# A change to a kernel

A Trainium2 kernel in raw Bass. Each change is traced through the code before it is run; then its result is given, and at the end why.

## The inputs

From the reference program:

~~~python
D_MODEL = 1024
BATCH = 1
SEQ = 512
DEPTH = 1
N_HEADS = 16
HEAD_DIM = 64
N_KV_GROUPS = 4
HEADS_PER_GROUP = N_HEADS // N_KV_GROUPS
CMP_BLOCK = 32
CMP_STRIDE = 16
CMP_HIDDEN = 256
SEL_BLOCK = 64
N_SELECT = 16
WINDOW = 512
NSA_Q_BLOCK = 64
FORCE = 1e4
CONV_DIM = D_MODEL
CONV_WIDTH = 3
N_MEM = 256
MEM_HEADS = 4
MEM_HEAD_DIM = D_MODEL // MEM_HEADS
REL_BUCKETS = 32
REL_MAX_DIST = 128
D_FF = 2816
EPS = 1e-6
NEG = -1e30
NSA_WIDTH = N_HEADS * HEAD_DIM
KV_WIDTH = N_KV_GROUPS * HEAD_DIM
MEM_WIDTH = MEM_HEADS * MEM_HEAD_DIM
IN_SPLITS = (NSA_WIDTH, 6 * KV_WIDTH, 3 * N_HEADS, 3 * CONV_DIM, MEM_WIDTH, 3 * D_MODEL)
IN_WIDTH = NSA_WIDTH + 6 * KV_WIDTH + 3 * N_HEADS + 3 * CONV_DIM + MEM_WIDTH + 3 * D_MODEL
DEPTH_2 = 2
HEAD_DIM_2 = D_MODEL // N_HEADS
HD = N_HEADS * HEAD_DIM_2
D_FF_2 = ((8 * D_MODEL + 3 * 256 - 1) // (3 * 256)) * 256
PLE_DIM = 256
BLOCK_Q = 128
N_A = DEPTH_2 // 2
N_B = DEPTH_2 - N_A
_drawn_inputs = setup_inputs
def setup_inputs(seed=0):
    out = dict(first_inputs(seed))
    for name, value in second_inputs(seed + 1).items():
        if name != "x":
            out[name + "_2"] = value
    return out
def setup_inputs(seed=0):
    import zlib
    import numpy as np
    out = dict(_drawn_inputs(seed))
    spreads = {}
    factors = {'q_norm_g': 8.0,
     'k_norm_g': 8.0,
     'cmp_pe_k': 8.0,
     'cmp_pe_v': 4.69,
     'conv_b': 5.753,
     'mem_norm_g': 8.0,
     'mem_q_norm_g': 8.0,
     'mem_k_norm_g': 8.0,
     'ffn2_norm_g': 3.076,
     'attn_norm_g_2': 3.402,
     'shared_norm_g_2': 4.027,
     'shared_b_f_2': 5.988,
     'shared_k_norm_g_2': 8.0,
     'fox_q_norm_g_2': 8.0,
     'ple_norm_g_2': 46.756,
     'ffn_norm_g_2': 4.469}
    for name, (base, spread) in spreads.items():
        noise = np.random.default_rng([zlib.crc32(name.encode()), seed]).standard_normal(out[name].shape)
        drawn = base * np.exp(spread * noise) if base else spread * noise
        out[name] = __import__('jax').numpy.asarray(drawn.astype(out[name].dtype))
    for name, factor in factors.items():
        out[name] = (out[name] * factor).astype(out[name].dtype)
    return out
~~~

## The kernel

This version passes the check below. Parts that the changes do not touch are left out, as marked.

~~~python
from contextlib import ExitStack
import concourse.bass as bass
import numpy as np
from concourse import mybir
F32 = mybir.dt.float32
F32R = mybir.dt.float32r
ACT = mybir.ActivationFunctionType
ALU = mybir.AluOpType
AX = mybir.AxisListType
P = 128
D = 1024
S = 512
NCH = D // P
# ... lines 14 to 30 left out
STREAM = [
    ("ffn0_in", 44, K8), ("ffn0_out", 16, K11),
    ("qkv0", 20, K8), ("conv", 32, K8), ("qmem", 8, K8), ("memkv", 16, K8), ("gnsa", 8, K8),
    ("gmem", 8, K8), ("wo0", 8, K8),
    ("ffn1_out", 16, K11),
    ("sb_qkv", 24, K8), ("sb_o", 8, K8),
    ("ffn2_out", 16, K11),
    ("ple0_proj", 2, K8), ("ple0_gate", 8, K8),
    ("fox_q", 8, K8), ("fox_kv", 16, K8), ("fox_o", 8, K8),
    ("ffn3_out", 16, K11),
    ("ple1_proj", 2, K8), ("ple1_gate", 8, K8),
]
def stream_plan():
    first, blocks, place = {}, [], []
    n = {K8: 0, K11: 0}
    for name, units, nk in STREAM:
        first[name] = len(blocks)
        for _ in range(units):
            blocks.append(nk)
            place.append(n[nk])
            n[nk] += 1
    return first, blocks, place
U0, BLOCKS, PLACE = stream_plan()
UNITS = {name: units for name, units, _ in STREAM}
NU = len(BLOCKS)
# ... lines 56 to 62 left out
BEFORE = {1: "wo0", 2: "sb_o", 3: "fox_o"}
RING_START = {0: 0, U0["ffn1_out"]: 0, U0["ffn2_out"]: 3, U0["ffn3_out"]: 1}
# ... lines 65 to 78 left out
LO, HI, LO_USE, PREV_LO, PREV_HI = ring_plan()
# ... lines 80 to 108 left out
UPDATES = ["ffn0_out", "wo0", "ffn1_out", "sb_o", "ffn2_out", "ple0_gate", "fox_o", "ffn3_out", "ple1_gate"]
# ... lines 110 to 140 left out
def build(nc, w8, w11, ws, x_t, mem_t, p_t, vec_d, con_d, wg_d, wf_d, cw1_d, cw2_d, rel_d, hot_d, out_t):
    es = ExitStack()
    with es:
# ... lines 144 to 146 left out
        def sem(name):
            if name not in sems:
                sems[name] = es.enter_context(nc.semaphore(name))
            return sems[name]
# ... lines 151 to 173 left out
        with ExitStack() as ph:
            raw = [sb(f"raw{i}", [P, K11 * P], F32, ph) for i in range(5)]
        w_lo = [sb(f"w_lo{i}", [P, K11 * P], F32R) for i in range(5)]
        w_hi = [sb(f"w_hi{i}", [P, K11 * P], F32R) for i in range(3)]
# ... lines 178 to 310 left out
        def groups(eng, name, per, body, ahead=0, first=0):
            u, n = U0[name], UNITS[name]
            its = n // per
            alone = ahead and (u + n + ahead > NU or BLOCKS[u + n] != BLOCKS[u])
# ... lines 315 to 323 left out
        def steady(eng, body, run=None):
# ... lines 325 to 337 left out
            def wait(self, n):
                self.eng.wait_ge(self.sem, self.off + n)
# ... lines 340 to 367 left out
        tiles = {
# ... lines 369 to 375 left out
            "qmem": [("norm", qm[:, c, :], negmq[:, c % 2:c % 2 + 1], "mean_mem", 2) for c in range(8)],
# ... lines 377 to 390 left out
        for nm, units, nk in STREAM:
# ... lines 392 to 397 left out
        squares0 = {nm: NCH * n for n, nm in enumerate(["ffn0_in", "ffn0_out", "mem", "wo0", "ffn1_out", "sb_o", "ffn2_out",
                                                    "ple0_gate", "fox_o", "ffn3_out"])}
# ... lines 400 to 407 left out
        early_out = {"sb_o": 6, "fox_o": 5}
# ... lines 409 to 411 left out
        def _(eng):
            def load(v):
                nk = BLOCKS[v]
# ... lines 415 to 418 left out
                src = (w8 if nk == K8 else w11)[bass.ds(PLACE[v], 1)]
                eng.dma_start(raw[LO[v]][:, 0:nk * P], src.rearrange("a p n -> p (a n)"))\
                   .then_inc(sem(f"w_raw{LO[v]}"), 16)
# ... lines 422 to 449 left out
            kv0 = U0["fox_kv"]
# ... lines 451 to 502 left out
        def _(eng):
            mm = eng.matmul
            def unit(u, off, dst, hi, lo, nk, start=True, stop=True, kbase=0, w0=0, parts=None, place=None):
                v = u + off
                high, low = w_hi[HI[v]], w_lo[LO[v]]
                eng.wait_ge(sem("w_lo_ready"), v + 1)
                for b in range(nk):
# ... lines 510 to 516 left out
                    last = mm(dst, high[:, w], lo[:, kbase + b], start=False, stop=stop and b == nk - 1)
# ... lines 518 to 799 left out
            def unit_steps(u, dst, hi, lo, parts=None):
                high, low = w_hi[HI[u]], w_lo[LO[u]]
                eng.wait_ge(sem("w_lo_ready"), u + 1)
# ... lines 803 to 916 left out
            def memory_values(left):
# ... lines 918 to 922 left out
                for i in range(NCH):
                    high, low = w_hi[HI[u + i]], w_lo[LO[u + i]]
                    eng.wait_ge(sem("w_lo_ready"), u + i + 1)
# ... lines 926 to 999 left out
            def merged_out():
                u, xb = U0["wo0"], x0["wo0"]
# ... lines 1002 to 1020 left out
            def stick_breaking():
# ... lines 1022 to 1133 left out
                c, uo = NCH - 1, U0["sb_o"]
                def out(k):
                    if k >= 4:
                        eng.wait_ge(sem("x_done"), x0["sb_o"] + k - 3)
                    yield from unit_steps(uo + k, out_bank("sb_o", k)[:, :], o_hi, o_lo, ("out_taken", SINCE["s_out_taken"]))
# ... lines 1139 to 1152 left out
            def forgetting():
                uq, uk, uo = U0["fox_q"], U0["fox_kv"], U0["fox_o"]
# ... lines 1155 to 1269 left out
                def out(k):
                    if k >= 4:
                        eng.wait_ge(sem("x_done"), x0["fox_o"] + k - 3)
                    yield from unit_steps(uo + k, out_bank("fox_o", k)[:, :], b_hi, b_lo, ("out_taken", SINCE["f_out_taken"]))
# ... lines 1274 to 1303 left out
            left = project("qmem", a_hi, a_lo, midway=lambda: mean("mem", NMEM, 7), at=7,
# ... lines 1305 to 1317 left out
        def _(eng):
# ... lines 1319 to 1323 left out
            def split(v):
                nk = BLOCKS[v]
                eng.wait_ge(sem(f"w_raw{LO[v]}"), 16 * (LO_USE[v] + 1))
# ... lines 1327 to 1330 left out
                act(w_hi[HI[v]][:, 0:nk * P], raw[LO[v]][:, 0:nk * P], ACT.Copy).then_inc(sem("w_hi_ready"), 1)
# ... lines 1332 to 1352 left out
            def updated(name, norm=None):
                two, xb = UNITS[name] // NCH, x0[name]
                parts = late_squares if name in ("ffn1_out", "ffn2_out", "ffn3_out") else squares
# ... lines 1356 to 1571 left out
            def project(name, n=S, midway=None):
# ... lines 1573 to 1592 left out
                for t, tile in enumerate(ts):
                    ahead(name, 0, t, 4)
                    if tile[0] == "norm":
# ... lines 1596 to 1598 left out
                        eng.wait_ge(sem("tile_seen"), sq - sq0["qmem"] + 1)
# ... lines 1600 to 1859 left out
            def forgetting():
                uq, uk = U0["fox_q"], U0["fox_kv"]
# ... lines 1862 to 1906 left out
                ahead("fox_kv", 0, 0, 4)
                square(8)
                head_root(8)
                ahead("fox_kv", 0, 1, 4)
                for c in range(NCH):
# ... lines 1912 to 1914 left out
                    if c + 1 < NCH:
                        ahead("fox_kv", 0, 2 * c + 2, 4)
                        square(9 + c)
                        head_root(9 + c)
                    copies(c, (0, 1))
                    copies(c, (2, 3, 4))
                    if c + 1 < NCH:
                        ahead("fox_kv", 0, 2 * c + 3, 4)
                    out_high(c)
            def ple(n):
                name = f"ple{n}"
                def copy(t):
                    if t % 4 == 3:
                        eng.wait_ge(sem("unit_done"), U0[name + "_proj"] + t // 4 + 1)
                    else:
                        eng.wait_ge(sem("proj_done"), 6 * n + 3 * (t // 4) + t % 4 + 1)
                    act(proj[:, t, :], bank[4 + t % 4][:, :], ACT.Copy).then_inc(sem("proj_copied"), 1)
                for t in range(4):
                    copy(t)
                ahead(name + "_proj", 0, 0, 4)
                root(name, b=3)
                for t in range(4, 8):
                    copy(t)
                ahead(name + "_proj", 0, 1, 4)
                if n == 0:
                    eng.wait_ge(sem("wf_in"), 16)
                    act(wf_hi[:, :], wf_raw[:, :], ACT.Copy).then_inc(sem("gate_w_hi"), 1)
                for c in range(NCH):
                    ahead(name + "_gate", 0, c, 4)
                    eng.wait_ge(sem("ple_scaled"), NCH * n + c + 1)
                    act(bank[c % 4][:, :], bank[c % 4][:, :], ACT.Sigmoid).then_inc(sem("sigmoid_done"), 1)
                    if n == 0 and c == NCH - 1:
                        high_parts("attn1_norm", b_hi, S, (c,), split_banks)
                    if n == 0:
                        eng.wait_ge(sem("x_done"), x0["ple0_gate"] + c + 1)
                        if c >= 2:
                            eng.wait_ge(sem("square_added"), squares0["ple0_gate"] + c - 1)
                        act(ple_squares[c % 2][:, :], x[:, c, :], ACT.Square).then_inc(sem("x_squared"), 1)
                    if n == 0 and c < NCH - 1:
                        high_parts("attn1_norm", b_hi, S, (c,), split_banks)
            eng.dma_start(rel[:, :], rel_d).then_inc(sem("rel_in"), 16)
            eng.dma_start(vec[:, :], vec_d).then_inc(sem("vec_in"), 16)
            eng.dma_start(con[:, 0:2 * P], con_d[:, 0:2 * P]).then_inc(sem("const_in"), 16)
            split(0)
            ffn(0)
            eng.wait_ge(sem("const_rest"), 16)
            block_qkv()
            nsa()
            eng.wait_ge(sem("conv_done"), NCH)
            def mem_parts(t):
                if t == 1:
                    eng.wait_ge(sem("mem_in"), 16)
                if t in (1, 2, 3, 4):
                    for k in (2 * t - 2, 2 * t - 1):
                        act(m_hi[:, k, :], memx[:, k, :], ACT.Copy, scale=vcol("mem", k)).then_inc(sem("mem_hi"), 1)
                        if k >= 2:
                            eng.wait_ge(sem("square_added"), squares0["mem"] + k - 1)
                        act(sqtmp[:, k % 2 * NMEM:(k % 2 + 1) * NMEM], memx[:, k, :], ACT.Square)\
                            .then_inc(sem("x_squared"), 1)
                if t == 7:
                    root("mem", NMEM, 7, mem_rstd)
            log_exp_tables()
            project("qmem", midway=mem_parts)
            project("memkv", NMEM)
            memory_values()
            mem_attention()
            gate_tiles("gmem", "tmp_ready", split_base["gmem"], b_hi)
            ffn(1)
            ahead("sb_qkv", 0, 0, 4)
            root("attn0")
            act(mask_r[:, :], cst("below"), ACT.Copy).then_inc(sem("masks"), 1)
            act(ident_r[:, :], ident, ACT.Copy).then_inc(sem("masks"), 1)
            act(tri_r[:, :], cst("neg_tri"), ACT.Copy).then_inc(sem("masks"), 1)
            act(ones_r[:, :], cst("neg_ones"), ACT.Copy).then_inc(sem("masks"), 1)
            stick_breaking()
            ffn(2)
            ple(0)
            forgetting()
            ffn(3)
            ple(1)
        @block.vector
        def _(eng):
# ... lines 1997 to 2002 stand in the diff
                own(eng.scalar_tensor_tensor(out=y, in0=v, scalar=1.5, in1=y, op0=ALU.add, op1=ALU.mult))
            def normalize(name, src, gain, hi, lo, n, used, mean=True, b=4, chunks=range(NCH), late=False, rstd=rstd):
                q = split_base[f"{name}_norm"]
                if mean and not late:
                    wait("rstd_ready", mean_no[name] + 1)
                    refine(rstd[:, 0:n], bank[b][:, 0:n])
                if used:
                    wait("unit_done", used)
                def rest(k):
                    wait("hi_done", q + k + 1)
                    eng.tensor_tensor(lo[:, k, :], tmp[k % 2][:, 0:n], hi[:, k, :].bitcast(F32), ALU.subtract)\
                        .then_inc(sem("lo_done"), 1)
                for k in chunks:
                    wait("lo_done", q + k + 1)
                    if name == "ffn0" and k % 2 == 0:
                        wait(f"x_in{k // 2}", 16)
                    if late:
                        ins = eng.tensor_scalar(tmp[k % 2][:, 0:n], src[:, k, :], vcol(gain, k), None, ALU.mult)
                    else:
                        ins = eng.scalar_tensor_tensor(out=tmp[k % 2][:, 0:n], in0=src[:, k, :], scalar=vcol(gain, k),
                                                       in1=rstd[:, 0:n], op0=ALU.mult, op1=ALU.mult)
                    ins.then_inc(sem("tmp_ready"), 1)
                    if k > chunks[0]:
                        rest(k - 1)
                rest(chunks[-1])
            def scaled(norm, k, parts=tmp):
                wait("lo_done", split_base[f"{norm}_norm"] + k + 1)
                eng.tensor_scalar(parts[k % 2][:, :], x[:, k, :], vcol(norm, k), None, ALU.mult)\
                    .then_inc(sem("tmp_ready"), 1)
            def low(norm, k, hi, lo, parts=tmp):
                wait("hi_done", split_base[f"{norm}_norm"] + k + 1)
                eng.tensor_tensor(lo[:, k, :], parts[k % 2][:, :], hi[:, k, :].bitcast(F32), ALU.subtract)\
                    .then_inc(sem("lo_done"), 1)
            def update(name, factor, norm=None):
                u, xb = U0[name], x0[name]
                two = UNITS[name] // NCH
                late = name in ("ffn1_out", "ffn2_out", "ffn3_out")
                parts = late_squares if late else squares
                own(eng.memset(sqsum[:, :], 0.0))
                for k in range(NCH):
                    wait("unit_done", u + two * (k + 1))
                    if late:
                        own(eng.tensor_tensor(bank[k % 4][:, :], bank[k % 4][:, :], rstd[:, :], ALU.mult))
                    eng.scalar_tensor_tensor(out=x[:, k, :], in0=out_bank(name, k)[:, :], scalar=factor, in1=x[:, k, :],
                                             op0=ALU.mult, op1=ALU.add).then_inc(sem("x_done"), 1)
                    if norm is not None:
                        wait("hi_done", split_base[f"{norm}_norm"] + k + 1)
                        eng.scalar_tensor_tensor(out=a_lo[:, k, :], in0=x[:, k, :], scalar=vcol(norm, k),
                                                 in1=a_hi[:, k, :].bitcast(F32), op0=ALU.mult, op1=ALU.subtract)\
                            .then_inc(sem("lo_done"), 1)
                    wait("x_squared", squares0[name] + k + 1)
                    if k:
                        wait("square_added", squares0[name] + k)
                    eng.tensor_tensor(sqsum[:, :], sqsum[:, :], parts[k % 2][:, :], ALU.add).then_inc(sem("square_added"), 1)
                if norm is not None:
                    eng.sem_inc(sem("tmp_ready"), NCH)
                wait("square_added", squares0[name] + NCH)
                eng.sem_inc(sem("sqsum_done"), 1)
                wait("mean_high", split_means.index(norm) + 1)
                eng.tensor_tensor(sum_lo[:, :], sqsum[:, :], sum_hi[:, :].bitcast(F32), ALU.subtract).then_inc(sem("mean_low"), 1)
            def pairs(f):
                name, q = BEFORE[f], split_base[f"ffn{f}"]
                u, xb, tb, gain = U0[name], x0[name], split_base[f"ffn{f}_parts"], f"ffn{f}"
                def event(n, t):
                    wait(n, pair_no(f, t) + 1)
                def half_a(t):
                    return bank[t % 2][:, 0:256]
                def half_b(t):
                    return bank[2 + t % 2][:, 0:256]
                def half_d(t):
                    return bank[3 - t % 2][:, 256:S]
                def s1(t):
                    event("c_w21", t)
                    if t:
                        wait("c_sum_lo", 3 * pair_no(f, t) - 2)
                    eng.tensor_tensor(bank[5][:, :], bank[4][:, :], u_raw[t % 2][:, S:2 * S], ALU.add).then_inc(sem("c_sum"), 1)
                def s2(t):
                    landed(eng, f, t, "a11")
                    wait("c_sum", 3 * pair_no(f, t) + 1)
                    if t:
# ... lines 2083 to 2101 left out
                def low_sum(k, t):
                    i = slot(f, f"s{k}", t)
                    wait("c_sum_hi", 3 * pair_no(f, t) + k)
                    eng.tensor_tensor(lo_s[i][:, :], bank[4 + k][:, :], hi_s[i][:, :].bitcast(F32), ALU.subtract)\
# ... lines 2106 to 2110 left out
                        own(eng.tensor_tensor(half_d(t), half_d(t), tmp[0][:, 0:256], ALU.add))
                        wait("tmp_ready", q + t)
                        eng.tensor_tensor(act_t[0][:, 0:256], half_d(t), rstd[:, 0:256], ALU.mult).then_inc(sem("c_quarter"), 1)
                    else:
                        wait("lo_done", 2 + tb + 16)
                        eng.tensor_tensor(act_t[0][:, 0:256], half_d(t), tmp[0][:, 0:256], ALU.add)                            .then_inc(sem("c_quarter"), 1)
                def gate(t):
                    product_done(eng, f, 3, t)
                    if t == 0:
                        wait("c_quarter", quarter(f, t, "g1"))
                        eng.tensor_tensor(act_t[0][:, 0:256], act_t[0][:, 0:256], rstd[:, 0:256], ALU.mult)
                    own(eng.tensor_tensor(half_b(t), half_b(t), tmp[0][:, 256:S], ALU.add))
                    eng.tensor_tensor(act_t[0][:, 256:S], half_b(t), rstd[:, 256:S], ALU.mult).then_inc(sem("gate_scaled"), 1)
                def c22(t):
                    if t:
                        wait("tmp_ready", q + t)
                    wait("c_snapshot", 3 * pair_no(f, t) + 3)
                    eng.tensor_tensor(tmp[1][:, 256:S], half_b(t), tmp[1][:, 0:256], ALU.add).then_inc(sem("c_quarter"), 1)
                def hidden(t):
                    wait("silu_done", NF * f + t + 1)
                    product_done(eng, f, 4, t)
                    wait("c_quarter", quarter(f, t, "c22"))
                    eng.scalar_tensor_tensor(out=h_full[:, t, 0:256], in0=act_t[0][:, 0:256], scalar=-1.0, in1=half_a(t),
                                             op0=ALU.mult, op1=ALU.mult)
                    eng.scalar_tensor_tensor(out=h_full[:, t, 256:S], in0=act_t[0][:, 256:S], scalar=-1.0, in1=tmp[1][:, 256:S],
                                             op0=ALU.mult, op1=ALU.mult).then_inc(sem("tmp_ready"), 1)
                def hidden_low(*chunks):
                    for h in chunks:
                        wait("hi_done", q + h + 1)
                        eng.tensor_tensor(h_lo[:, h, :], h_full[:, h, :], h_hi[:, H_PLACE[h], :].bitcast(F32), ALU.subtract)\
                            .then_inc(sem("lo_done"), 1)
                own(eng.memset(sqsum[:, :], 0.0))
                for k in range(NCH):
                    wait("unit_done", u + k + 1)
                    eng.scalar_tensor_tensor(out=x[:, k, :], in0=out_bank(name, k)[:, :], scalar=1.0, in1=x[:, k, :],
                                             op0=ALU.mult, op1=ALU.add).then_inc(sem("x_done"), 1)
                    j = k // 2
                    if k == 1:
                        s1(0)
                        s2(0)
                        s3(0)
                    if k == 2:
                        low_sum(1, 0)
                    if k % 2 == 0:
                        wait("hi_done", tb + 2 * k + 1)
                        if k == 6:
                            s2(1)
                            s3(1)
                        eng.tensor_tensor(t1_full[:, j, :], a_even[:, 0:256], a_even[:, 256:S], ALU.subtract)                            .then_inc(sem("tmp_ready"), 1)
                        eng.tensor_tensor(b1_lo[:, j, :], a_even[:, 0:256], b1_hi[:, j, :].bitcast(F32), ALU.subtract)                            .then_inc(sem("lo_done"), 1)
                    else:
                        wait("x_done", xb + k + 1)
                        if k > 1:
                            wait("lo_done", 2 + tb + 2 * k - 2)
                        own(eng.scalar_tensor_tensor(out=z[:, 0, :], in0=x[:, k, 256:S], scalar=vcol(gain, k),
                                                     in1=t1_full[:, j, :], op0=ALU.mult, op1=ALU.add))
                        eng.scalar_tensor_tensor(out=z[:, 1, :], in0=x[:, k - 1, 0:256], scalar=vcol(gain, k - 1),
                                                 in1=z[:, 0, :], op0=ALU.mult, op1=ALU.subtract)
                        eng.scalar_tensor_tensor(out=z[:, 2, :], in0=x[:, k, 0:256], scalar=vcol(gain, k), in1=z[:, 0, :],
                                                 op0=ALU.mult, op1=ALU.subtract).then_inc(sem("tmp_ready"), 1)
                        wait("hi_done", tb + 2 * k + 1)
                        eng.scalar_tensor_tensor(out=b2_lo[:, j, :], in0=x[:, k, :], scalar=vcol(gain, k),
                                                 in1=b2_hi[:, j, :].bitcast(F32), op0=ALU.mult, op1=ALU.subtract)                            .then_inc(sem("lo_done"), 1)
                    wait("x_squared", squares0[name] + k + 1)
                    if k:
                        wait("square_added", squares0[name] + k)
                    eng.tensor_tensor(sqsum[:, :], sqsum[:, :], squares[k % 2][:, :], ALU.add).then_inc(sem("square_added"), 1)
                    if k == NCH - 1:
                        wait("square_added", squares0[name] + NCH)
                        eng.sem_inc(sem("sqsum_done"), 1)
                    if k == 3:
                        low_sum(2, 0)
                    if k == 4:
                        low_sum(3, 0)
                        s1(1)
                    if k == 5:
                        s4(0)
                    wait("hi_done", tb + 2 * k + 2)
                    if k % 2 == 0:
                        eng.tensor_tensor(t1_lo[:, j, :], t1_full[:, j, :], t1_hi[:, j, :].bitcast(F32), ALU.subtract)                            .then_inc(sem("lo_done"), 1)
# ... lines 2191 to 2196 stand in the diff
                g1(0)
                low_sum(1, 1)
                low_sum(2, 1)
                s4(1)
                low_sum(3, 1)
                c22(0)
                wait("rstd_ready", mean_no[gain] + 1)
                eng.scalar_tensor_tensor(out=sqtmp[:, :], in0=bank[3][:, :], scalar=EPS, in1=rstd[:, :], op0=ALU.add,
                                         op1=ALU.mult).then_inc(sem("mean_seen"), 1)
                wait("mean_seen", f)
                own(eng.scalar_tensor_tensor(out=sqtmp[:, :], in0=sqtmp[:, :], scalar=-0.5, in1=rstd[:, :], op0=ALU.mult,
                                             op1=ALU.mult))
                own(eng.scalar_tensor_tensor(out=rstd[:, :], in0=sqtmp[:, :], scalar=1.5, in1=rstd[:, :], op0=ALU.add,
                                             op1=ALU.mult))
                gate(0)
                s1(2)
                s2(2)
                s3(2)
                for t in range(1, NF - 2):
                    if t > 1:
                        gate(t - 1)
                    s4(t + 1)
                    hidden(t - 1)
                    for k in (1, 2, 3):
                        low_sum(k, t + 1)
                    g1(t)
                    s1(t + 2)
                    s2(t + 2)
                    c22(t)
                    s3(t + 2)
                t = NF - 2
                gate(t - 1)
                s4(t + 1)
                hidden(t - 1)
                for k in (1, 2, 3):
                    low_sum(k, t + 1)
                g1(t)
                c22(t)
                hidden_low(0, 1, 2, 3, 4)
                t = NF - 1
                gate(t - 1)
                hidden(t - 1)
                hidden_low(5, 6, 7)
                hidden_low(8, 9)
                c22(t)
                g1(t)
                hidden_low(10, 11, 12, 13)
                gate(t)
                hidden_low(14, 15, 16, 17)
                hidden(t)
                hidden_low(18, 19, 20, 21)
            def ffn(f, used=None):
                if f == 0:
                    wait("w_hi_ready", 1)
                    eng.tensor_tensor(w_lo[0][:, 0:K8 * P], raw[0][:, 0:K8 * P], w_hi[0][:, 0:K8 * P].bitcast(F32),
                                      ALU.subtract).then_inc(sem("w_lo_ready"), 1)
                    for k in range(NCH):
                        if k == 2:
                            wait("w_hi_ready", 2)
                            eng.tensor_tensor(w_lo[1][:, 0:K8 * P], raw[1][:, 0:K8 * P], w_hi[1][:, 0:K8 * P].bitcast(F32),
                                              ALU.subtract).then_inc(sem("w_lo_ready"), 1)
                        wait("hi_done", k + 1)
                        eng.scalar_tensor_tensor(out=a_lo[:, k, :], in0=x[:, k, :], scalar=vcol("ffn0", k),
                                                 in1=a_hi[:, k, :].bitcast(F32), op0=ALU.mult, op1=ALU.subtract)\
                            .then_inc(sem("lo_done"), 1)
                    eng.sem_inc(sem("tmp_ready"), NCH)
                    wait("table_raw", 1)
                    for h in range(2):
                        eng.tensor_copy(table[:, h * 512:(h + 1) * 512], bank[6 + h][0:NH, :])\
                            .then_inc(sem("table_ready"), 1)
                    total = bank[5][:, :]
                    for c in range(NCH):
                        wait("x_squared", squares0["ffn0_in"] + c + 1)
                        if c == 0:
                            eng.tensor_copy(total, squares[0][:, :]).then_inc(sem("square_added"), 1)
                        else:
                            wait("square_added", squares0["ffn0_in"] + c)
                            eng.tensor_tensor(total if c < NCH - 1 else sqsum[:, :], total, squares[c % 2][:, :], ALU.add)\
                                .then_inc(sem("square_added"), 1)
                    wait("square_added", squares0["ffn0_in"] + NCH)
# ... lines 2277 to 2280 left out
                def body(i):
                    for j in range(2):
# ... lines 2283 to 2294 left out
                        eng.tensor_tensor(col(h_lo, h), tmp[j][:, :], col(h_hi, h).bitcast(F32), ALU.subtract)\
# ... lines 2296 to 2300 left out
                if f >= 2:
                    wait("p_hi_done", f - 1)
                    eng.tensor_tensor(p_lo[:, :, :], p_raw[:, :, :], p_hi[:, :, :].bitcast(F32), ALU.subtract)\
# ... lines 2304 to 2343 left out
            def small_rest(lo, full, hi, count):
                wait("gate_w_hi", count)
                eng.tensor_tensor(lo[:, :], full[:, :], hi[:, :].bitcast(F32), ALU.subtract)\
                    .then_inc(sem("gate_w_split"), 1)
            def block_qkv():
# ... lines 2349 to 2372 left out
                def square_low(g):
                    wait("square_ready", g + 1)
                    eng.tensor_tensor(square_lo, bank[4 + g % 2][:, :], square_hi.bitcast(F32), ALU.subtract)\
# ... lines 2376 to 2437 left out
            def nsa():
# ... lines 2439 to 2477 left out
                def cmp_low(c):
                    wait("n_cadded", c + 1)
                    own(eng.tensor_reduce(low.rearrange("p (i h) -> p i h", h=2), logits, AX.X, ALU.min))
                    eng.tensor_tensor(logits, logits, each(low), ALU.subtract).then_inc(sem("n_cmin"), 1)
# ... lines 2482 to 2586 left out
            def gmem():
# ... lines 2588 to 2591 left out
                def low(c):
                    wait("hi_done", q + c + 1)
                    eng.tensor_tensor(col(b_lo, c), tmp[c % 2][:, :], col(b_hi, c).bitcast(F32), ALU.subtract)\
# ... lines 2595 to 2607 left out
            def stick_breaking():
# ... lines 2609 to 2613 left out
                def query_low(c):
                    wait("s_high", 2 * c + 1)
                    eng.tensor_tensor(sq[:, 1, :], bank[6][:, :], sq[:, 0, :].bitcast(F32), ALU.subtract)\
# ... lines 2617 to 2620 left out
                def key_low(c):
                    wait("s_high", 2 * c + 2)
                    eng.tensor_tensor(sk[:, 1, :], bank[7][:, :], sk[:, 0, :].bitcast(F32), ALU.subtract)\
# ... lines 2624 to 2640 left out
                def soft_low(c, ops, done):
                    for o in ops:
                        at = slice(S * o, S * o + S)
                        wait("s_hi", 5 * c + o + 1)
                        last = eng.tensor_tensor(sp_lo[:, at], sp[:, at], sp_hi[:, at].bitcast(F32), ALU.subtract)
                    last.then_inc(sem(done), 1)
                def out(c):
                    wait("out_hi", c + 1)
                    eng.tensor_tensor(o_lo[:, c, :], bank[5][:, :], o_hi[:, c, :].bitcast(F32), ALU.subtract)\
# ... lines 2650 to 2670 left out
            def forgetting():
                uq, uk = U0["fox_q"], U0["fox_kv"]
# ... lines 2673 to 2696 left out
                def cumsum():
                    wait("f_softplus", 1)
                    eng.tensor_tensor_scan(fcum[:, :], fl[:, 2, :], fl[:, 1, :], 0.0, ALU.add, ALU.subtract)\
# ... lines 2700 to 2720 left out
                def out(c):
                    wait("out_hi", SINCE["f_out_hi"] + c + 1)
                    eng.tensor_tensor(b_lo[:, c, :], bank[7][:, :], b_hi[:, c, :].bitcast(F32), ALU.subtract)\
# ... lines 2724 to 2799 left out
            def mem_parts(t):
                if t in (2, 3, 4, 5):
                    for k in (2 * t - 4, 2 * t - 3):
                        wait("mem_hi", k + 1)
                        eng.scalar_tensor_tensor(out=m_lo[:, k, :], in0=memx[:, k, :], scalar=vcol("mem", k),
                                                 in1=m_hi[:, k, :].bitcast(F32), op0=ALU.mult, op1=ALU.subtract)\
# ... lines 2806 to 2816 left out
                    eng.sem_inc(sem("sqsum_done"), 1)
                if t == NCH:
                    wait("rstd_ready", mean_no["mem"] + 1)
                    refine(mem_rstd[:, 0:NMEM], bank[7][:, 0:NMEM])
            project("qmem", rstd, midway=mem_parts)
            project("memkv", mem_rstd, NMEM)
            mem_attention()
            gmem()
            ffn(1)
            wait("rstd_ready", mean_no["attn0"] + 1)
            refine(rstd[:, :], bank[4][:, :])
            stick_breaking()
            ffn(2)
            ple(0)
            forgetting()
            ffn(3)
            ple(1)
        @block.gpsimd
        def _(eng):
            def rest(v):
                nk = BLOCKS[v]
                eng.wait_ge(sem("w_hi_ready"), v + 1)
                eng.tensor_tensor(w_lo[LO[v]][:, 0:nk * P], raw[LO[v]][:, 0:nk * P],
                                  w_hi[HI[v]][:, 0:nk * P].bitcast(F32), ALU.subtract).then_inc(sem("w_lo_ready"), 1)
            def rests(a, b):
                for v in range(a, min(b, NU)):
                    rest(v)
            def pairs(f):
                def low(what, t, src, high, done):
                    i, n = slot(f, what, t), pair_no(f, t)
                    eng.wait_ge(sem(high), n + 1)
                    eng.tensor_tensor(lo_s[i][:, :], src, hi_s[i][:, :].bitcast(F32), ALU.subtract).then_inc(sem(done), 1)
                def a11(t):
                    eng.wait_ge(sem("c_sum"), 3 * pair_no(f, t) + 3)
                    low("a11", t, raw_s[slot(f, "a11", t)][:, :], "c_h11", "c_l11")
                def a12(t):
                    eng.wait_ge(sem("c_s4"), pair_no(f, t) + 1)
                    low("a12", t, raw_s[slot(f, "a12", t)][:, :], "c_h12", "c_l12")
                def a22(t):
                    low("a22", t, u_raw[t % 2][:, S:2 * S], "c_h22", "c_l22")
                def s4(t):
                    low("s4", t, raw_s[slot(f, "s4", t)][:, :], "c_hs4", "c_l4")
                a11(0)
                a12(0)
                s4(0)
                a22(0)
                a11(1)
                a12(1)
                s4(1)
                a22(1)
                a11(2)
                for t in range(1, NF - 1):
                    s4(t + 1)
                    a22(t + 1)
                    a12(t + 1)
                    if t + 2 < NF:
                        a11(t + 2)
            eng.wait_ge(sem("w_lo_ready"), 2)
            eng.wait_ge(sem("lo_done"), 2 + NCH)
            rests(2, 3)
            eng.wait_ge(sem("table_ready"), 2)
            eng.dma_start(table_d[:, :], table[:, :]).then_inc(sem("table_stored"), 16)
            rests(3, 12)
            eng.wait_ge(sem("table_stored"), 16)
            for h in range(0, NH, 4):
                src = bass.AP(tensor=table_d, offset=h * 1024, ap=[[1024, 4], [0, P], [1, 1024]])
                dst = rows_d[h:h + 4, :].rearrange("h (p n) -> h p n", n=1024)
                eng.dma_start(dst, src).then_inc(sem("rows_stored"), 16)
                rests(12 + 2 * h, 20 + 2 * h)
            rests(44, U0["qkv0"] + 3)
            eng.wait_ge(sem("unit_done"), U0["qkv0"])
            eng.dma_start(wg_raw[:, :], wg_d).then_inc(sem("wg_in"), 16)
            eng.dma_start(cw2[:, :, :, :], cw2_d).then_inc(sem("cw2_in"), 16)
            for half in range(2):
                eng.dma_start(cw1[half][:, :, :], cw1_d[half]).then_inc(sem(f"cw1_in{half}"), 16)
            rests(U0["qkv0"] + 3, U0["qkv0"] + 7)
            for half in range(2):
                eng.wait_ge(sem("cw1_used"), half + 1)
                eng.dma_start(cw1[half][:, :, :], cw1_d[2 + half]).then_inc(sem(f"cw1_in{half}"), 16)
            rests(U0["qkv0"] + 7, U0["qmem"] + 3)
# ... lines 2897 to 2905 stand in the diff
            eng.dma_start(p_raw[:, :, :], p_t[0]).then_inc(sem("p_in"), 16)
            rests(U0["ffn2_out"] + 3, U0["ple0_proj"] + 3)
            eng.wait_ge(sem("unit_done"), U0["ple0_proj"])
            eng.dma_start(wf_raw[:, :], wf_d).then_inc(sem("wf_in"), 16)
            rests(U0["ple0_proj"] + 3, U0["fox_q"] + 3)
            def mask_terms(c):
                eng.wait_ge(sem(f"f_terms{c % 2}"), 64 * (c // 2) + 64)
                for i in f_order:
                    for p in range(2):
                        v = terms[c % 2][:, p, p_at[i] + i * P:p_at[i] + (i + 1) * P]
                        eng.tensor_tensor(v, v, cst("causal", S)[:, S - P:S], ALU.add)\
                            .then_inc(sem("f_terms_ready"), 1)
            rests(U0["fox_q"] + 3, U0["fox_kv"] + 3)
# ... lines 2919 to 2925 stand in the diff
            eng.dma_start(p_raw[:, :, :], p_t[1]).then_inc(sem("p_in"), 16)
            rests(U0["ffn3_out"] + 3, NU)
def constants():
    con = np.zeros((P, NCON), np.float32)
    r, c = np.arange(P)[:, None], np.arange(P)[None, :]
    def put(name, v):
        con[:, CON[name]:CON[name] + v.shape[1]] = v
    put("ident", np.eye(P))
    put("mean_d", np.full((P, P), 1.0 / D))
    put("mean_head", (r // HD == c // HD) / HD)
    put("mean_mem", np.full((P, P), 1.0 / 256))
    put("neg_tri", -1.0 * (r >= c))
    put("neg_ones", np.full((P, P), -1.0))
    put("below", -BIG * (c >= r))
    c4 = np.arange(S)[None, :]
    put("cum", 1.0 * (c4 >= r))
    put("causal", BIG * (384 + r - c4 < 0))
    dist = 511 - np.arange(1024)
    n = np.maximum(dist, 0)
    large = 16 + (np.log(np.maximum(n, 1).astype(np.float32) / 16) / np.float32(np.log(128 / 16))
                  * 16).astype(np.int32)
    bucket = np.where(n < 16, n, np.minimum(large, NREL - 1))
    hot = np.zeros((33, 1024), np.float32)
    hot[np.where(dist >= 0, bucket, 32), np.arange(1024)] = -1.0
    return con, hot
def kernel(**inputs):
    import concourse.bacc as _bacc
    from concourse.bass_utils import run_bass_kernel_spmd as _run
    a = {k: np.asarray(v) for k, v in inputs.items()}
    def blocks(w, cols=None):
        k, m = w.shape
        return w.reshape(k // P, P, m // P, P).transpose(2, 1, 0, 3).reshape(m // P, P, k)
    def rows(w):
        return w.reshape(4, 2, P, 2, S).transpose(3, 0, 2, 1, 4).reshape(NCH, P, D)
    def ffn_in(w):
        b = blocks(w)
        return np.stack([b[:NF], b[NF:]], 1).reshape(2 * NF, P, D)
    def ffn_out(w):
        b = blocks(w).reshape(NCH, P, 2, K11 * P)
        return b.transpose(0, 2, 1, 3).reshape(2 * NCH, P, K11 * P)
    def proj(w):
        return w.reshape(2, P, 2, 4, P).transpose(2, 1, 3, 0, 4).reshape(2, P, D)
    perm = np.concatenate([np.arange(HD) + HD * h for x in range(2) for r in range(4)
                           for h in (8 * x + r, 8 * x + 4 + r)])
    w_in = a["w_in"][0]
    at = np.cumsum([0, 1024, 1536, 48, 3072, 1024, 3072])
    wq, wkv, wg, wc, wqm, wm = (w_in[:, at[i]:at[i + 1]] for i in range(6))
    conv = np.stack([blocks(wc[:, :D][:, perm]), blocks(wc[:, D:2 * D][:, perm]), blocks(wc[:, 2 * D:][:, perm]),
                     blocks(wm[:, D:2 * D][:, perm])], 1).reshape(32, P, D)
    block_q, block_kv = blocks(wq[:, perm]), blocks(wkv)
    block_qkv = np.concatenate([block_kv[0:6], block_q[0:1], block_kv[8:10], block_kv[6:8], block_q[1:8], block_kv[10:12]])
    kvf = a["shared_w_kvf_2"]
    w8 = np.concatenate([
        ffn_in(a["ffn1_w_in"][0]), block_qkv, conv, blocks(wqm),
        blocks(a["w_mem_kv"][0][:, :D]), rows(a["w_mem_kv"][0][:, D:]), blocks(wm[:, :D][:, perm]), blocks(wm[:, 2 * D:][:, perm]), blocks(a["w_out"][0][perm]),
        blocks(a["sb_w_qkv_2"][0]).reshape(3, NCH, P, D).swapaxes(0, 1).reshape(3 * NCH, P, D), blocks(a["sb_w_o_2"][0]),
        proj(a["ple_w_proj_2"][0]), blocks(a["ple_w_gate_2"][0]),
        blocks(a["fox_w_q_2"][0]), blocks(kvf[:, :2 * D]).reshape(2, NCH, P, D).swapaxes(0, 1).reshape(2 * NCH, P, D),
        blocks(a["fox_w_o_2"][0]),
        proj(a["ple_w_proj_2"][1]), blocks(a["ple_w_gate_2"][1])])
    w11 = np.concatenate([ffn_out(a["ffn1_w_out"][0]), ffn_out(a["ffn2_w_out"][0]), ffn_out(a["ffn_w_d_2"][0]),
                          ffn_out(a["ffn_w_d_2"][1])])
    def even_first(w):
        return w.reshape(-1, P, 4, 2, P).swapaxes(2, 3).reshape(-1, P, D)
    ws = even_first(np.concatenate([ffn_in(a["ffn2_w_in"][0]), ffn_in(a["ffn_w_gu_2"][0]), ffn_in(a["ffn_w_gu_2"][1])]))
    def cols(v):
        return v.reshape(-1, P).T
    def twice(v):
        return np.concatenate([v, v])[:, None]
    def pe(v):
        return np.pad(v.reshape(16, P).T, ((0, 0), (0, 16)))
    anyv = np.ones((P, 4), np.float32)
    anyv[:31, 0] = 0.0
    vec = np.concatenate([
        cols(a["ffn1_norm_g"][0]), cols(a["mix_norm_g"][0]), cols(a["ffn2_norm_g"][0]), cols(a["attn_norm_g_2"][0]),
        cols(a["attn_norm_g_2"][1]), cols(a["shared_norm_g_2"]), cols(a["ffn_norm_g_2"][0]), cols(a["ffn_norm_g_2"][1]),
        cols(a["ple_norm_g_2"][0]), cols(a["ple_norm_g_2"][1]), cols(a["mem_norm_g"][0]),
        cols(a["conv_w"][0][:, perm]), cols(a["conv_b"][0][perm]),
        twice(a["q_norm_g"][0]), twice(a["k_norm_g"][0]), cols(a["mem_q_norm_g"][0]), cols(a["mem_k_norm_g"][0]),
        twice(a["shared_k_norm_g_2"]), twice(a["fox_q_norm_g_2"][0]), pe(a["cmp_pe_k"][0]), pe(a["cmp_pe_v"][0]),
# ... lines 3006 to 3030 left out
~~~

## The check

Each version is built for the chip and then run in the instruction-level simulator with its race detector on. The run must end, and the outputs must be finite and agree with the reference within bounds. A version can fail by a data race, a semaphore race, a deadlock, NaN or inf, wrong values, a read of memory that it has not written, or a refusal by the build. The simulator fills memory that was never written with NaN and refuses most reads of bytes that still belong to an earlier tile.

## Change 1, to the kernel above

~~~diff
--- before.py
+++ after.py
@@ -1997,6 +1997,11 @@
             own = Link(eng, "vector_step")
             def wait(name, n):
                 eng.wait_ge(sem(name), n)
+            def weight_low(v):
+                nk = BLOCKS[v]
+                wait("w_hi_ready", v + 1)
+                eng.tensor_tensor(w_lo[LO[v]][:, 0:nk * P], raw[LO[v]][:, 0:nk * P],
+                                  w_hi[HI[v]][:, 0:nk * P].bitcast(F32), ALU.subtract).then_inc(sem("w_lo_ready"), 1)
             def refine(y, v):
                 own(eng.scalar_tensor_tensor(out=v, in0=v, scalar=EPS, in1=y, op0=ALU.add, op1=ALU.mult))
                 own(eng.scalar_tensor_tensor(out=v, in0=v, scalar=-0.5, in1=y, op0=ALU.mult, op1=ALU.mult))
@@ -2191,6 +2196,8 @@
                     else:
                         eng.scalar_tensor_tensor(out=tx_lo[:, :, j, :], in0=z[:, :, :], scalar=-1.0,
                                                  in1=tx_hi[:, :, j, :].bitcast(F32), op0=ALU.mult, op1=ALU.subtract)                            .then_inc(sem("lo_done"), 1)
+                    if k < NCH - 3:
+                        weight_low(U0[name] + k + 3)
                 eng.sem_inc(sem("tmp_ready"), NCH)
                 wait("mean_high", split_means.index(gain) + 1)
                 eng.tensor_tensor(sum_lo[:, :], sqsum[:, :], sum_hi[:, :].bitcast(F32), ALU.subtract).then_inc(sem("mean_low"), 1)
@@ -2897,9 +2904,9 @@
             eng.wait_ge(sem("conv_done"), NCH)
             eng.wait_ge(sem("out_taken"), NCH)
             eng.dma_start(memx[:, :, :], mem_t).then_inc(sem("mem_in"), 16)
-            rests(U0["qmem"] + 3, U0["ffn1_out"])
+            rests(U0["qmem"] + 3, U0["wo0"] + 3)
             pairs(1)
-            rests(U0["ffn1_out"], U0["ffn2_out"])
+            rests(U0["ffn1_out"], U0["sb_o"] + 3)
             pairs(2)
             rests(U0["ffn2_out"], U0["ffn2_out"] + 3)
             eng.wait_ge(sem("tmp_ready"), split_base["ffn2"] + NF)
@@ -2919,7 +2926,7 @@
             for c in range(NCH):
                 mask_terms(c)
                 rests(U0["fox_kv"] + 3 + 2 * c, U0["fox_kv"] + 5 + 2 * c)
-            rests(U0["fox_kv"] + 19, U0["ffn3_out"])
+            rests(U0["fox_kv"] + 19, U0["fox_o"] + 3)
             pairs(3)
             rests(U0["ffn3_out"], U0["ffn3_out"] + 3)
             eng.wait_ge(sem("tmp_ready"), split_base["ffn3"] + NF)
~~~

### Trace

1. The diff, in order.
 - Hunk 1 adds `weight_low(v)` on the Vector engine. It waits `w_hi_ready >= v+1`, reads `raw[LO[v]]` and `w_hi[HI[v]]`, writes `w_lo[LO[v]]` and increments `w_lo_ready`.
 - Hunk 2 calls it in Vector `pairs(f)`, at the end of iteration k for k = 0..4, with unit `U0[name] + k + 3`.
 - Hunk 3 cuts GpSimd's `rests` at `U0["wo0"] + 3` and at `U0["sb_o"] + 3`.
 - Hunk 4 cuts the third at `U0["fox_o"] + 3`.

2. Unit numbers from `STREAM`: ffn0_in 0, ffn0_out 44, qkv0 60, conv 80, qmem 112, memkv 120, gnsa 136, gmem 144, wo0 152, ffn1_out 160, sb_qkv 176, sb_o 200, ffn2_out 208, ple0_proj 224, ple0_gate 226, fox_q 234, fox_kv 242, fox_o 258, ffn3_out 266.

3. Is every unit still split exactly once?
 - For f=1, GpSimd takes 115..154. Vector takes 155 at k=0, 157 at k=2 and 159 at k=4. GpSimd resumes at 160.
 - For f=2, GpSimd ends at 202, Vector takes 203..207, and GpSimd resumes at 208.
 - For f=3, the mask loop at c=7 runs `rests(259, 261)`. The new line is `rests(261, 261)`, which is empty. Vector takes 261..265, and GpSimd resumes at 266.
 - The count is complete, so no PE threshold goes unserved through a missing unit.

4. Are the operands legal? The operation matches GpSimd's `rest`: three SBUF tensors, full 128 partitions, 1024 columns for K8, an F32R output and a bitcast F32 input. Vector already performs it in `ffn(0)` on `w_lo[0]` and `w_lo[1]`. Both inputs start at partition 0, so the different-quadrant hazard does not arise. No buffer is added, so space is unchanged.

5. Who writes the inputs of `weight_low(155)`? `split(v)` on ScalarE waits for the raw DMA and then writes `w_hi` with `.then_inc(sem("w_hi_ready"), 1)`. Vector waits `w_hi_ready >= 156`, which orders both the raw landing and the high part. The inputs are covered.

6. May the wait for `w_hi_ready` close a cycle? At k=0, Vector holds for split 155 after waiting for unit 152. The high ring has three slots, so if it rotates without a break, split 155 takes the slot of 152, whose completion is already waited for. ScalarE's position for that split in these loops is left out. No cycle is visible in the printed lines.

7. Now the counter. `w_lo_ready` is read as a unit number: `unit_steps` says `eng.wait_ge(sem("w_lo_ready"), u + 1)`, and `unit` and `memory_values` use the same form. That reading holds only if increment number v+1 always belongs to unit v.
 - Before the change, one in-order GpSimd queue made every increment after the first two.
 - The first two come from Vector in `ffn(0)`, and GpSimd opens with `eng.wait_ge(sem("w_lo_ready"), 2)`. That handover is ordered.

8. Is the new handover from GpSimd to Vector ordered? Take f=2, where `unit_steps` is printed. GpSimd owes increments 201, 202 and 203 for units 200, 201 and 202. Vector's k=0 waits `unit_done >= 201`. PE produced that after waiting `w_lo_ready >= 201`, so unit 200's low part is ordered. Units 201 and 202 are not named by this wait.

9. Do other k=0 waits on Vector name units 201 and 202?
 - `hi_done` at tb+1 and tb+2 and `x_squared` come from ScalarE.
 - `w_hi_ready >= 204` also comes from ScalarE. It proves splits 201 and 202 were issued and completed, because ScalarE is in order and its updates fire on completion. That releases GpSimd's `rest(201)` and `rest(202)` but does not by itself finish them.
 - `weight_low` has no wait on `w_lo_ready`.

10. Could slot reuse supply the order indirectly? The low ring has five slots, so in an unbroken rotation raw 203 follows raw 198. Its reload can require only low part 198. The high slot of 203 follows that of 200, so it can require unit 200's readers. Neither names GpSimd's reads for 201 or 202. Lines 1327 to 1330 are left out, but slot protection alone does not call for that order.

11. A possible schedule for f=2, if PE starts unit 202 only after it ends unit 200: GpSimd has completed 200 and 201, so the value is 202, and it is still subtracting unit 202. In that case Vector can have passed `unit_done >= 201` and `w_hi_ready >= 204`, and finishes 203. The value becomes 203. In that case PE's wait for unit 202 is `>= 203`, met by Vector's increment. PE could then read `w_lo[LO[202]]` while GpSimd writes it. The wait that GpSimd's increment should satisfy can be met by Vector's. The Trainium skill's architecture page says the engines run in parallel and synchronise only through semaphores, so nothing implicit closes this.

12. Does k=1 restore the order? Its wait `unit_done >= 202` comes after the k=0 increment has been issued. It depends on `w_lo_ready >= 202`. It cannot repair an earlier increment.

13. Are f=1 and f=3 the same? `forgetting` uses the same `unit_steps` for `fox_o`, with units 258 to 260 on GpSimd and 261 from Vector. Its mask waits precede `rests` on GpSimd and give Vector no completion of unit 260. For f=1, the body of `merged_out` is left out, so its order is not settled here.

14. Is the return from Vector to GpSimd ordered? GpSimd resumes after `pairs(f)`, whose `a11(2)` waits for the `c_sum` of pair 2. Vector issues `s3(2)` after its whole k loop, so increments for k=0..4 precede it in Vector's queue. This direction closes.

15. Is the earlier start of GpSimd's `pairs` a problem? `a11(0)` waits `c_sum >= 3*n+3`, and Vector's `s3(0)` runs at k=1. Slot aliasing rests on left-out lines, so no fault is claimed.

16. The weights are covered once each and the return handover is ordered. The forward handover is likely open, because no wait in the printed lines orders Vector's increments of `w_lo_ready` after GpSimd's last one, while PE's thresholds assume unit order. The unordered `w_lo` read follows from the same cause but comes after the ambiguous wait. The forecast is a semaphore race, reported first on `w_lo_ready`. The remaining doubt is an ordering wait in the unprinted ScalarE or PE lines.

Verdict before the run: it fails with a semaphore race (chance of passing: 14 in 100).

### Result

The version failed with a semaphore race.

~~~text
SemaphoreRace: DVE (I-25713) increments semaphore 132:w_lo_ready from 155 to 156 and is not ordered after PE (I-6551)'s wait for it >= 155, which can be met by Pool (I-30441) (incremented it to 155) and also by this update: on hardware the wait may pass after either.
~~~

## Trying a fix

Steps 8 to 11 found this missing forward handover. The message shows it for f=1: DVE's increment from 155 to 156 (unit 155) is unordered with Pool's to 155, which PE's wait for unit 154 counts. `weight_low` must first wait for `w_lo_ready` at v, covering all three passes.

~~~diff
--- before.py
+++ after.py
@@ -2001,4 +2001,5 @@
                 nk = BLOCKS[v]
                 wait("w_hi_ready", v + 1)
+                wait("w_lo_ready", v)
                 eng.tensor_tensor(w_lo[LO[v]][:, 0:nk * P], raw[LO[v]][:, 0:nk * P],
                                   w_hi[HI[v]][:, 0:nk * P].bitcast(F32), ALU.subtract).then_inc(sem("w_lo_ready"), 1)
~~~

Each Vector increment now follows all v earlier increments, so it also follows those that PE's wait for v counts. The wait adds no visible cycle: Pool's last `rest` before each handover needs only high parts already proved by `w_hi_ready >= v + 1`. The return handover stays ordered through `c_sum`. No space is added. The remaining risk is a left-out ScalarE position at a later k, or a buffer order that the first race hid. Chance of passing: 82 in 100.

The patched version passed the check.

The run confirms that the added wait lets all three passes complete with correct outputs; the patched version was not run on a chip. It cures the fault. GpSimd's last low parts and Vector's first one can no longer overlap at the handover. Only the wait at k = 0 is needed for it: at k = 1 to 4, `wait("w_lo_ready", v)` asks for the preceding increment, which is Vector's own.

## Why change 1 failed

For a wait for at least a count, an uncounted increment is safe when ordered after the wait, or after the increments that the wait counted. This is a settled rule of the check, and the message reports its breach. Before the change, one GpSimd queue made all the increments after Vector's first two, so order came with the queue. A chip could be harmed, since PE could read a low part still being written.

The trace in hindsight. The forecast was right and the cause matches. Steps 8 and 9 decided it: at f=1 Vector's waits release GpSimd's last low part without requiring its completion. The trace worked the case on f=2, while the message shows the fault at f=1, which settles the doubt that step 13 left about `merged_out`. The run stopped at f=1; the patched version has the wait in all three. Steps 6, 8 to 11, 13, 14 and 15 rested partly on left-out lines. The pass of the patched version bears out that no cycle arises at step 6, that the return handover of step 14 is ordered and that the earlier start in step 15 does no harm. The message bears out, for f=1, that no left-out wait gives the order that step 10 found missing. The unordered `w_lo` read of step 16 has the same cause, and the added wait removes it.

To carry over. When part of a counted sequence of increments moves to another engine, check at each handover that the new engine's first increment is ordered after the old engine's last one, or else after every wait that it could help to meet without being counted by it. A wait on an upstream semaphore that both engines use does not by itself give that order.
